# A change to a kernel

A Trainium2 kernel in raw Bass. Each change is traced through the code before it is run; then its result is given, and at the end why.

## The inputs

From the reference program:

~~~python
D_MODEL = 1024
BATCH = 1
SEQ = 512
DEPTH = 2
GLA_HEADS = 4
GLA_DK = 64
GLA_DV = 128
GLA_RANK = 16
GLA_TAU = 16.0
GLA_CHUNK = 64
DIFF_HEADS = 4
DIFF_DH = 64
DIFF_DV = 2 * DIFF_DH
Q_BLOCK = 128
REL_BUCKETS = 32
REL_MAX_DIST = 128
N_GROUPS = 4
EXPERTS_PER_GROUP = 8
N_EXPERTS = N_GROUPS * EXPERTS_PER_GROUP
TOP_K = 2
D_EXPERT = D_MODEL // 2
RMS_EPS = 1e-6
GLA_QK_W = GLA_HEADS * GLA_DK
GLA_V_W = GLA_HEADS * GLA_DV
DIFF_QK_W = DIFF_HEADS * 2 * DIFF_DH
DIFF_V_W = DIFF_HEADS * DIFF_DV
IN_SPLITS = (GLA_QK_W, GLA_QK_W, GLA_V_W, GLA_V_W, GLA_RANK, GLA_RANK,
             DIFF_QK_W, DIFF_QK_W, DIFF_V_W, D_MODEL, D_MODEL)
D_IN = GLA_QK_W * 2 + GLA_V_W * 2 + GLA_RANK * 2 + DIFF_QK_W * 2 + DIFF_V_W + D_MODEL * 2
HEAD_DIM = 64
D_MIX = D_MODEL
N_Q_HEADS = 8
N_KV_HEADS = 2
GQA_GROUP = N_Q_HEADS // N_KV_HEADS
ATTN_W = N_Q_HEADS * HEAD_DIM
KV_W = N_KV_HEADS * HEAD_DIM
N_SG_HEADS = 4
SG_W = N_SG_HEADS * HEAD_DIM
SG_CHUNK = 128
N_CONV_GROUPS = 4
def setup_inputs(seed=0):
    out = dict(first_inputs(seed))
    for name, value in second_inputs(seed + 1).items():
        if name != "x":
            out[name + "_2"] = value
    return out
def setup_inputs(seed=0):
    import zlib
    import numpy as np
    out = dict(_drawn_inputs(seed))
    spreads = {}
    factors = {'gla_b_up': 4.742,
     'gla_norm_g': 3.679,
     'diff_qnorm_g': 7.592,
     'diff_knorm_g': 8.0,
     'diff_lambda': 5.028,
     'diff_subnorm_g': 3.385,
     'b_router_group': 8.0,
     'b_router_expert': 5.876,
     'norm1_g_2': 3.873,
     'q_norm_g_2': 8.0,
     'k_norm_g_2': 8.0,
     'sg_norm_g_2': 8.0,
     'norm2_g_2': 5.01}
    for name, (base, spread) in spreads.items():
        noise = np.random.default_rng([zlib.crc32(name.encode()), seed]).standard_normal(out[name].shape)
        drawn = base * np.exp(spread * noise) if base else spread * noise
        out[name] = __import__('jax').numpy.asarray(drawn.astype(out[name].dtype))
    for name, factor in factors.items():
        out[name] = (out[name] * factor).astype(out[name].dtype)
    return out
~~~

## The kernel

This version passes the check below. Parts that the changes do not touch are left out, as marked.

~~~python
import math
from contextlib import ExitStack
import numpy as np
import concourse.bass as bass
from concourse import mybir
ALU = mybir.AluOpType
ACT = mybir.ActivationFunctionType
F32R = mybir.dt.float32r
F32 = mybir.dt.float32
I32 = mybir.dt.int32
AX_X = mybir.AxisListType.X
P = 128
D = 1024
KD = D // P
SEQ = 512
NT = SEQ // P
DEPTH = 2
EPS = 1e-6
CH = 64
NCH = SEQ // CH
GQK, GV, RANK = 256, 512, 16
BUCKETS, HEADS = 32, 4
NEXP, NGRP, EPG = 32, 4, 8
# ... lines 24 to 31 left out
NOWHERE = 4096.0
# ... lines 33 to 39 stand in the diff
BLOCKS = NEXP + EXTRA
# ... lines 41 to 59 left out
    def __init__(self, sem, per, credit=0):
        self.sem, self.per, self.credit, self.given = sem, per, credit, 0
    def more(self, k=1):
        self.given += k
        return k
    def at(self, step, n):
        return step * self.per + (self.credit + n)
# ... lines 67 to 69 left out
        self.order, self.done, self.freed = order, done, freed
        count, last, self.nth, self.banks, self.priors = {}, {}, {}, {}, {}
# ... lines 72 to 83 left out
    def by(self, name):
        return self.freed[self.order[self.index[name]][1]]
    def freed_at(self, step, name):
        return self.by(name).at(step, self.nth[name])
# ... lines 88 to 111 left out
    for tile, sums in KEYS_VALUES:
        t += [(tile, "A")] + [(name, "A") for name in sums]
# ... lines 114 to 155 left out
PAIRS = 4 * NT
# ... lines 157 to 159 left out
def filled(j):
    return [FILL[j][0]] if j in FILL and FILL[j][2] == 3 else []
def values_of(j):
    return (j - 6) // 4 if j >= 6 and j % 4 == 2 else None
# ... lines 164 to 183 stand in the diff
    for i in range(KF):
        t += [(("ug", i), "V", (2 * i + 2) % 8), (("uv", i), "V", (2 * i + 3) % 8)]
    t += [(("dn", m), "V", (2 * KF + 2 + m) % 8) for m in range(KD)]
# ... lines 187 to 204 left out
        self.at = {b[0]: n for n, b in enumerate(blocks)}
# ... lines 206 to 211 left out
        before = [last for _, last, s, _ in self.blocks[:n] if s == self.slot(name)]
# ... lines 213 to 222 left out
def program(nc, ctx, inp, out):
# ... lines 224 to 227 left out
    psum = ctx.enter_context(nc.psum_tensor("psum", [P, 8, 512], F32))
    xT = sb("xT", [P, KD, SEQ])
    at = nc.sbuf_base
    hT = sb("hT", [P, KD, SEQ])
    h_low = nc.alloc_sbuf_tensor_at("s_h_low", [P, KD, SEQ], F32R, offset=at)
    at = nc.sbuf_base
# ... lines 234 to 237 left out
    at = nc.sbuf_base
# ... lines 239 to 241 left out
    at = nc.sbuf_base
    T = sb("temps", [P, 4, 512])
    rank_high = nc.alloc_sbuf_tensor_at("s_rank_high", [P, 512], F32R, offset=at + 2048)
    at = nc.sbuf_base
    aT = sb("aT", [P, 2, NT, P])
    aT_high = nc.alloc_sbuf_tensor_at("s_aT_high", [P, 2, 512], F32R, offset=at)
    ident = sb("ident", [P, P])
# ... lines 249 to 252 left out
    at = nc.sbuf_base
    keep = sb("keep", [P, SEQ])
    keep_high = nc.alloc_sbuf_tensor_at("s_keep_high", [P, 512], F32R, offset=at)
    at = nc.sbuf_base
# ... lines 257 to 260 left out
    par = sb("par", [P, 160])
    mod = sb("mod", [P, 48])
    at = nc.sbuf_base
# ... lines 264 to 328 left out
    bq, bk, bv = U[:, 0:4], U[:, 4:6], U[:, 6].rearrange("p (t c) -> p t c", t=NT)
    su, sv = U[:, 7:9], U[:, 9:11].rearrange("p a (t c) -> p (a t) c", c=256)
    cb, cc = U[:, 11:13], U[:, 13:15]
    cos_t, sin_t, sv_raw = U[:, 15], U[:, 16], U[:, 15:17]
    bp = U[:, 17:21]
# ... lines 334 to 341 left out
    few = lamv
    squares_1 = [U[:, 22 + k, :] for k in range(4)] + [T[:, k, :] for k in range(4)]
# ... lines 344 to 354 stand in the diff
    hid_hi = [units_high[:, k, :] for k in range(6)] + [aT_high[:, 0, :], aT_high[:, 1, :], keep_high[:, :], wup_high[:, :], cact_high[:, :]]
    hid_hi += [hid_low[:, k, :] for k in range(KF - EARLY)]
    hid_lo = [h_low[:, k, :] for k in range(KD)] + [slot_rows_low[:, k, :] for k in range(KD)] + [hid_low[:, 16 + k, :] for k in range(6)]
    up_rows = [hid_low[:, k, :] for k in range(KD)], [hid_low[:, KD + k, :] for k in range(KD)]
    PA = {"b_ada": 0, "n1": 48, "n2": 56, "bup": 64, "gn": 68, "sub": 69, "qn": 70, "kn": 71}
    NPA = 72
    PB = {"f0": 0, "f1": 44, "f2": 88, "n1": 132, "n2": 140, "qn": 148, "kn": 149, "cw": 150}
# ... lines 362 to 365 left out
    def sig(name, per, credit=0):
        return Signal(sem(name), per, credit)
    TA = Tickets(ta, sig("a_tickets_done", len(ta)),
                 {"V": sig("a_freed_by_vector", counts(ta, "V"), 2 * NT - 1), "A": sig("a_freed_by_scalar", counts(ta, "A"))})
    TB = Tickets(tb, sig("b_tickets_done", len(tb), len(tb)),
                 {"V": sig("b_freed_by_vector", counts(tb, "V"), KD), "A": sig("b_freed_by_scalar", counts(tb, "A"))})
# ... lines 372 to 424 left out
    m_scattered = [sem(f"m_scattered{u}") for u in range(2)]
# ... lines 426 to 432 stand in the diff
    inverse_made = sig("b_inverse_roots", 3)
    squares_added = sig("b_squares_added", 2)
    h_low_b = sig("b_h_low", 2 * KD)
    head_squared_b = sig("b_head_squared", 5)
    query_made = sig("b_query_made", 4)
    sv_squared = sig("b_sv_squared", NT)
    sv_mean = sig("b_sv_mean", 1)
    sv_normed = sig("b_sv_normed", NT)
    max_negated_b = sig("b_negated_max", PAIRS)
    sums_inverted = sig("b_sums_inverted", 4)
    gated, convolved = sig("b_gated", 2), sig("b_convolved", 2)
# ... lines 444 to 462 left out
    def tok(t, n=1):
        return slice(t * P, (t + n) * P)
# ... lines 465 to 671 left out
                    pool.wait_ge(TA.by(("L", NT * (h - 1) - 1, 1)).sem, TA.freed_at(l, ("L", NT * (h - 1) - 1, 1)))
# ... lines 673 to 676 left out
            pool.wait_ge(TA.done.sem, TA.done_at(l, ("L", HEADS * NT - 1, 1)))
# ... lines 678 to 729 left out
            pool.wait_ge(TB.freed["V"].sem, TB.freed["V"].at(l, 0))
# ... lines 731 to 742 left out
                    pool.wait_ge(TB.done.sem, TB.done_at(l, ("par", 1)))
# ... lines 744 to 746 left out
    def _(pe):
# ... lines 748 to 777 left out
            pe.wait_ge(TA.freed["V"].sem, l * TA.freed["V"].per + 1)
            def opened(name):
                prior = TA.prior(name)
                if prior:
                    pe.wait_ge(TA.by(prior).sem, TA.freed_at(l, prior))
                else:
                    pe.wait_ge(TA.freed["V"].sem, l * TA.freed["V"].per + max(TA.bank(name), 1))
                return psum[:, TA.bank(name), :]
            def done(last):
                last.then_inc(TA.done.sem, TA.done.more())
# ... lines 788 to 792 left out
            def block_parts(name):
                n = SPLIT_A.index(name)
                pe.wait_ge(weights_high_a.sem, weights_high_a.at(l, n + 1))
                pe.wait_ge(weights_low_a.sem, weights_low_a.at(l, n + 1))
                return slot_parts(4 + n % 2), slot_parts(RA.slot(name))
# ... lines 798 to 995 left out
                        pe.wait_ge(TA.by(("T", j)).sem, TA.freed_at(l, ("T", j)))
# ... lines 997 to 1140 left out
        with pe.Fori(0, DEPTH) as l:
            pe.wait_ge(TB.freed["V"].sem, TB.freed["V"].at(l, 0))
            def opened(name):
                prior = TB.prior(name)
                if prior:
                    pe.wait_ge(TB.by(prior).sem, TB.freed_at(l, prior))
                return psum[:, TB.bank(name), :]
            def done(last):
                last.then_inc(TB.done.sem, TB.done.more())
            def block_parts(name):
                n = SPLIT_B.index(name)
                pe.wait_ge(weights_high.sem, weights_high.at(l, n + 1))
                k = KF if name[0] == "dn" else KD
                return (*(parts[:, s, 0:size_b(name)].rearrange("p (k n) -> p k n", k=k) for s in (4 + n % 2, RB.slot(name))), n)
# ... lines 1155 to 1163 left out
            h_rows = tuple([x[:, k, :] for k in range(KD)] for x in h_parts)
# ... lines 1165 to 1169 left out
            def first_tiles(names, w, cols, norm, rows=h_rows, between=(None, None)):
                outs = [opened(name) for name in names]
                for k in range(KD):
                    pe.wait_ge(h_high_b.sem, h_high_b.at(l, KD * norm + k + 1))
                    for o, c0 in zip(outs, cols):
                        mm(o, w[0][:, k, c0:c0 + P], rows[0][k], k == 0, False)
                if between[0]:
                    between[0]()
                for o, c0 in zip(outs, cols):
                    term(o, w, c0, rows, 1, TERMS)
                if between[1]:
                    between[1]()
                pe.wait_ge(h_low_b.sem, h_low_b.at(l, KD * (norm + 1)))
                for o, c0 in zip(outs, cols):
                    done(term(o, w, c0, rows, 2, TERMS))
            def token_sums(name, added, norm):
                o = opened(name)
                pe.wait_ge(squares_added.sem, squares_added.at(l, norm + 1))
                for t in range(NT):
                    last = mm(o[:, t:t + 1], added[:, tok(t)], ones[:, 0:1], True, True)
                done(last)
# ... lines 1191 to 1203 left out
            def rope_swap(x):
                o = opened(("sw", x))
                if x == 0:
                    pe.wait_ge(rope_in.sem, rope_in.at(l, 3 * 16))
                raw = ("kk",) if x == 0 else ("q", x - 1)
                pe.wait_ge(TB.by(raw).sem, TB.freed_at(l, raw))
                done(mm(o, swap, T[:, 3, :] if x == 0 else bq[:, x - 1, :], True, True))
            pe.wait_ge(params_in_b.sem, params_in_b.at(l, 10 * 16))
# ... lines 1212 to 1222 stand in the diff
            o = opened(("vt",))
            pe.wait_ge(TB.by(("v",)).sem, TB.freed_at(l, ("v",)))
            for t in range(NT):
                last = pe.transpose(o[:, tok(t)], v_raw[:, tok(t)], ident[:])
            done(last)
            w = block_parts(("in", 0))
# ... lines 1229 to 1244 left out
            def weighted_values(i):
                o = opened(("pv", i))
                settle(pe)
                for c in range(2):
                    last_turned = ("T", NT * i + NT - 1, c)
                    pe.wait_ge(TB.by(last_turned).sem, TB.freed_at(l, last_turned))
                if i == 0:
                    pe.wait_ge(TB.by(("vt",)).sem, TB.freed_at(l, ("vt",)))
                for k in range(NT):
                    for c in range(2):
                        last = mm(o[64 * c:64 * c + 64, :], bv[:, k, 64 * (i // 2):64 * (i // 2) + 64], bwT[c][:, k, :], k == 0, k == NT - 1)
                done(last)
# ... lines 1257 to 1267 left out
            for j in range(PAIRS + 3):
                if j < PAIRS:
                    i, t = divmod(j, NT)
                    if t == 0:
                        pe.wait_ge(query_made.sem, query_made.at(l, i + 1))
                    if i % 2 == 0 and t == 0:
                        pe.wait_ge(TB.by(("k", i // 2)).sem, TB.freed_at(l, ("k", i // 2)))
                    banks = [opened(("L", j, c)) for c in range(2)]
# ... lines 1276 to 1281 stand in the diff
                    name, a, b = FILL[j]
                    w = block_parts(("in", 2 if name[0] in ("sv", "cb") else 3))
                    o = opened(name) if a == 0 else psum[:, TB.bank(name), :]
                    for n in range(a, b):
                        last = term(o, w, (256 if name[0] in ("cx", "cb") else 0) + P * name[1], h_rows, n)
                    if b == 3:
                        done(last)
                if j == PAIRS + 2:
                    w = block_parts(("wo", 0))
                    low_of_block(w)
                    outs = []
# ... lines 1293 to 1307 stand in the diff
                    if kind == "ws":
                        pe.wait_ge(tables_in.sem, tables_in.at(l, 6 * 16))
                        for h in range(4):
                            last = pe.transpose(o[:, tok(h)], wsr[:, h, :], ident[:])
                    elif kind == "svt":
                        x = BESIDE[j][1]
                        pe.wait_ge(TB.by(("sv", 1)).sem, TB.freed_at(l, ("sv", 1)))
# ... lines 1315 to 1362 left out
        pe.wait_ge(TB.freed["V"].sem, DEPTH * TB.freed["V"].per + KD)
# ... lines 1364 to 1368 left out
    def _(ve):
# ... lines 1370 to 1383 left out
        ve.memset(sc[:, 39:40], 0.0).then_inc(TA.freed["V"].sem, 2 * NT - 1)
        with ve.Fori(0, DEPTH) as l:
            linkA.given = 0
            def link(ins):
                ins.then_inc(linkA.sem, linkA.more())
                ve.wait_ge(linkA.sem, linkA.at(l, linkA.given))
            def done(name):
                ve.wait_ge(TA.done.sem, TA.done_at(l, name))
                return psum[:, TA.bank(name), :]
            def inverse_of_root(name):
                root = norm_roots[NORMS.index(name)]
                ve.wait_ge(TA.by(name).sem, TA.freed_at(l, name))
                link(ve.reciprocal(root, root))
                return root
# ... lines 1398 to 1401 left out
            def add_ada(j):
                o = done(("ada", j))[:, 0:P]
                if j in (0, 4):
                    ins = ve.tensor_copy(T[:, 0, 0:P], o)
                else:
                    ve.wait_ge(TA.by(("ada", j - 1)).sem, TA.freed_at(l, ("ada", j - 1)))
                    ins = ve.tensor_tensor(T[:, 0, 0:P], o, T[:, 0, 0:P], ALU.add)
# ... lines 1409 to 1417 left out
            ve.tensor_scalar(stat[:, 0:4], done(("n1",))[:, 0:4], 1.0 / D, EPS, ALU.mult, ALU.add).then_inc(TA.by(("n1",)).sem, TA.by(("n1",)).more())
# ... lines 1419 to 1422 left out
            ve.tensor_copy(par[:, 0:NPA], done(("par",))[:, 0:NPA]).then_inc(TA.by(("par",)).sem, TA.by(("par",)).more())
            ve.wait_ge(TA.by(("par",)).sem, TA.freed_at(l, ("par",)))
# ... lines 1425 to 1432 left out
                    ins.then_inc(TA.by(("nb",)).sem, TA.by(("nb",)).more())
# ... lines 1434 to 1544 left out
                        ve.wait_ge(TA.done.sem, TA.done_at(l, ("T", i - 2)))
# ... lines 1546 to 1551 left out
                                                                      ALU.add, ALU.max, sc[:, 8 + 2 * b + c:9 + 2 * b + c]).then_inc(TA.by(("L", i, c)).sem, TA.by(("L", i, c)).more())
                    ve.wait_ge(TA.by(("L", i, 1)).sem, TA.freed_at(l, ("L", i, 1)))
# ... lines 1554 to 1589 left out
            def add_square(k):
                ve.wait_ge(x_squared.sem, x_squared.at(l, NT + k + 1))
                ins = ve.tensor_tensor(U[:, 0, :], U[:, 0, :], U[:, k, :], ALU.add)
                if k < KD - 1:
                    link(ins)
                else:
                    ins.then_inc(squares_added_a.sem, squares_added_a.more())
# ... lines 1597 to 1605 left out
            ve.tensor_scalar(stat[:, 0:4], done(("n2",))[:, 0:4], 1.0 / D, EPS, ALU.mult, ALU.add).then_inc(TA.by(("n2",)).sem, TA.by(("n2",)).more())
# ... lines 1607 to 1766 left out
            for t in range(NT):
                if t < NT - 1:
                    add_rows(t + 1)
                for i in (2 * t, 2 * t + 1):
                    o = done(("yt", i))
                    for f in range(4):
                        k = 4 * (i % 2) + f
                        ins = ve.scalar_tensor_tensor(out=xT[:, k, tok(t)], in0=o[:, tok(f)], scalar=mod[:, 40 + k:41 + k], in1=xT[:, k, tok(t)], op0=ALU.mult, op1=ALU.add)
                    ins.then_inc(TA.by(("yt", i)).sem, TA.by(("yt", i)).more())
        ve.wait_ge(params_in.sem, (DEPTH + 1) * params_in.per)
        ve.wait_ge(TA.freed["V"].sem, DEPTH * TA.freed["V"].per + (2 * NT - 1))
        ve.memset(sc[:, 39:40], 0.0).then_inc(TB.freed["V"].sem, KD)
# ... lines 1779 to 1785 stand in the diff
                ins.then_inc(linkB.sem, linkB.more())
                ve.wait_ge(linkB.sem, linkB.at(l, linkB.given))
            def done(name):
                ve.wait_ge(TB.done.sem, TB.done_at(l, name))
                return psum[:, TB.bank(name), :]
            def inverse_of_root(which, sums):
# ... lines 1792 to 1813 stand in the diff
                ins = ve.tensor_tensor(squares[0], squares[0], squares[k], ALU.add)
                if k < KD - 1:
                    ins.then_inc(linkS, 1)
                    links[0] += 1
# ... lines 1818 to 1834 stand in the diff
                ve.wait_ge(TB.by(("sw", x)).sem, TB.freed_at(l, ("sw", x)))
                turned = ve.tensor_tensor(place, place, T[:, 2, :], ALU.add)
                if x == 0:
                    link(turned)
# ... lines 1839 to 1844 stand in the diff
                    inverse.then_inc(inverse_made.sem, inverse_made.more())
                    ve.tensor_tensor(T[:, 3, :], T[:, 3, :], done(("rk",)), ALU.mult).then_inc(TB.by(("rk",)).sem, TB.by(("rk",)).more())
                else:
                    link(inverse)
            for x in range(5):
                rope(x)
            def divide(i):
                o = done(("rb", i))
                ve.wait_ge(TB.by(("pv", i)).sem, TB.freed_at(l, ("pv", i)))
                ve.tensor_tensor(bq[:, i, :], bq[:, i, :], o, ALU.mult).then_inc(TB.by(("rb", i)).sem, TB.by(("rb", i)).more())
            for j in range(PAIRS + 3):
                if j < PAIRS:
                    i, t = divmod(j, NT)
                    b = 2 * (j % 2)
                    ve.wait_ge(TB.done.sem, TB.done_at(l, ("L", j, 1)))
                    link(ve.tensor_reduce(few[:, 152 + b:154 + b], psum[:, b:b + 2, :], AX_X, ALU.max))
                    r = 120 + 8 * i + 2 * t
                    ve.scalar_tensor_tensor(out=few[:, 156 + b:158 + b], in0=few[:, 152 + b:154 + b], scalar=-1.0, in1=few[:, r:r + 2],
                                            op0=ALU.mult, op1=ALU.mult).then_inc(max_negated_b.sem, max_negated_b.more())
                if j >= 4 and j % NT == 0:
                    i = j // NT - 1
# ... lines 1866 to 1885 stand in the diff
                    o = done(name)
                    ve.tensor_tensor(T[:, 2 + x, :].rearrange("p (t s) -> p t s", t=NT), o.rearrange("p (t s) -> p t s", t=NT),
                                     bsb[:, x:x + 1, :].to_broadcast([P, NT, P]), ALU.add).then_inc(TB.by(name).sem, TB.by(name).more())
                    ve.wait_ge(TB.by(name).sem, TB.freed_at(l, name))
                    ve.wait_ge(TB.by(("su", x)).sem, TB.freed_at(l, ("su", x)))
                    ve.tensor_tensor(su[:, x, :], T[:, 2 + x, :], su[:, x, :], ALU.mult).then_inc(gated.sem, gated.more())
                if j == PAIRS + 2:
# ... lines 1893 to 1899 stand in the diff
                    for t in range(NT):
                        ve.scalar_tensor_tensor(out=sv[:, t, :], in0=sv[:, t, :], scalar=few[:, 24 + t:25 + t], in1=gvb, op0=ALU.mult, op1=ALU.mult).then_inc(sv_normed.sem, sv_normed.more())
                if j in (4, 11):
# ... lines 1903 to 1908 stand in the diff
                if j == 15:
                    for x in range(2):
                        ve.wait_ge(TB.by(("cb", x)).sem, TB.freed_at(l, ("cb", x)))
                        ve.tensor_tensor(cb[:, x, :], T[:, x, :], cb[:, x, :], ALU.mult).then_inc(convolved.sem, convolved.more())
                for k in MIX_SPLIT.get(j, ()):
                    ve.wait_ge(mix_high.sem, mix_high.at(l, MIX_ORDER.index(k) + 1))
                    ve.tensor_tensor(h_low[:, k, :], mix[k], h_hi[:, k, :].bitcast(F32), ALU.subtract).then_inc(mix_low.sem, mix_low.more())
            for m in range(KD):
                ve.tensor_tensor(xT[:, m, :], done(("wo", m)), xT[:, m, :], ALU.add).then_inc(TB.by(("wo", m)).sem, TB.by(("wo", m)).more())
# ... lines 1918 to 1926 stand in the diff
            def low_hidden(k):
                ve.wait_ge(hidden_high.sem, hidden_high.at(l, k + 1))
                ve.tensor_tensor(hid_lo[k], hid[k], hid_hi[k].bitcast(F32), ALU.subtract).then_inc(hidden_low.sem, hidden_low.more())
# ... lines 1930 to 1944 left out
            for k in range(EARLY, KF):
# ... lines 1946 to 1955 stand in the diff
    @block.scalar
    def _(ae):
        def copy(o, i, scale=None):
            return ae.activation(o, i, ACT.Copy) if scale is None else ae.activation(o, i, ACT.Copy, scale=scale)
# ... lines 1960 to 1966 left out
        with ae.Fori(0, DEPTH) as l:
            settle(ae)
            before = ae.value_load(cells[0:1, 0:1], min_val=0, max_val=BLOCKS)
            def done(name):
                ae.wait_ge(TA.done.sem, TA.done_at(l, name))
                return psum[:, TA.bank(name), :]
            def squares(first, ready, rows=hT):
                for k in range(KD):
                    ready(k)
                    ae.activation(rows[:, k, :], xT[:, k, :], ACT.Square).then_inc(x_squared.sem, x_squared.more())
# ... lines 1977 to 1998 left out
                ae.wait_ge(TA.freed["V"].sem, l * TA.freed["V"].per + (2 * t + 1))
                ae.activation(hT[:, :, tok(t)], xT[:, :, tok(t)], ACT.Square).then_inc(x_squared.sem, x_squared.more())
            ae.wait_ge(TA.by(("n1",)).sem, TA.freed_at(l, ("n1",)))
# ... lines 2002 to 2008 left out
                    ae.wait_ge(TA.by(("nb",)).sem, TA.freed_at(l, ("nb",)))
# ... lines 2010 to 2088 left out
                    ae.wait_ge(TA.by(("L", 11, 1)).sem, TA.freed_at(l, ("L", 11, 1)))
# ... lines 2090 to 2097 left out
                        copy(wT[:, :, tok(j % NT)], o.rearrange("p (k s) -> p k s", k=NT)).then_inc(TA.by(("T", j)).sem, TA.by(("T", j)).more())
# ... lines 2099 to 2106 left out
                        ae.wait_ge(TA.by(("L", 15, 1)).sem, TA.freed_at(l, ("L", 15, 1)))
# ... lines 2108 to 2139 left out
            ae.wait_ge(TA.by(("n2",)).sem, TA.freed_at(l, ("n2",)))
# ... lines 2141 to 2151 left out
            def copy_x(number, u):
                ae.wait_ge(m_x_turned.sem, m_x_turned.at(number, u + 1))
                ae.wait_ge(m_in_read[1].sem, m_in_read[1].at(number, u - 1))
                for k in range(4):
                    for j in range(2):
                        slots, f = slice(P * k + CAP * j, P * k + CAP * j + CAP), 4 * j + k
                        ins = ae.activation(xsT[u % 2][:, k, CAP * j:CAP * j + CAP], psum[:, 2, slots], ACT.Identity,
# ... lines 2159 to 2185 left out
            for t in range(NT):
                for c in range(2):
                    rows = ys_rows[c * SEQ + t * P:c * SEQ + (t + 1) * P, :]
                    ae.dma_start(y01[t][c], rows).then_inc(y_loaded[t].sem, y_loaded[t].more(16))
        with ae.Fori(0, DEPTH) as l:
            def done(name):
                ae.wait_ge(TB.done.sem, TB.done_at(l, name))
                return psum[:, TB.bank(name), :]
# ... lines 2194 to 2203 stand in the diff
                last = {name: last for name, last, *_ in RB.blocks}[SPLIT_B[n - 2]]
                if n >= 2:
                    ae.wait_ge(TB.done.sem, TB.done_at(l, last))
# ... lines 2207 to 2219 stand in the diff
                name = ("kk",) if x == 0 else ("q", x - 1)
                o = done(name)
                if x >= 2:
                    ae.wait_ge(TB.done.sem, TB.done_at(l, ("ss", x - 2)))
                ae.activation(T[:, x % 2, :], o, ACT.Square).then_inc(head_squared_b.sem, head_squared_b.more())
                if x == 0:
                    take(name, T[:, 3, :], par[:, PB["kn"]:PB["kn"] + 1])
                else:
                    take(name, bq[:, x - 1, :], sc[:, 7:8])
# ... lines 2229 to 2244 stand in the diff
            head_root(1)
# ... lines 2246 to 2253 left out
            for j in range(PAIRS + 3):
                if j < PAIRS:
                    i, t = divmod(j, NT)
                    b = 2 * (j % 2)
                    ae.wait_ge(max_negated_b.sem, max_negated_b.at(l, j + 1))
                    for c in range(2):
                        if j >= 2:
                            ae.wait_ge(TB.done.sem, TB.done_at(l, ("T", j - 2, c)))
                        r = 120 + 8 * i + 2 * t + c
# ... lines 2263 to 2271 stand in the diff
                    i, t = divmod(j - 2, NT)
                    o = done(("T", j - 2, 0))
# ... lines 2274 to 2279 stand in the diff
                    x = BESIDE[j][1]
                    take(BESIDE[j], U[:, 9 + x, :])
                    ae.wait_ge(TB.by(BESIDE[j]).sem, TB.freed_at(l, BESIDE[j]))
                    for t in (2 * x, 2 * x + 1):
                        ae.activation(v_raw[:, 256 * (t % 2):256 * (t % 2) + 256], sv[:, t, :], ACT.Square, accum_out=few[:, 12 + t:13 + t]).then_inc(sv_squared.sem, sv_squared.more())
# ... lines 2285 to 2293 left out
                        ae.wait_ge(TB.done.sem, TB.done_at(l, ("cb", 1)))
                    if k < 4:
                        ae.wait_ge(TB.by(("rb", k)).sem, TB.freed_at(l, ("rb", k)))
# ... lines 2297 to 2306 left out
                copy(up_rows[0][k], xT[:, k, :], par[:, PB["n2"] + k:PB["n2"] + k + 1]).then_inc(h_high_b.sem, h_high_b.more())
# ... lines 2308 to 2333 left out
    for s, who in ((linkA, "A"), (linkB, "B")):
        assert s.given == LINKS[who], (who, s.given)
    for s in (TA.done, TB.done, router_scaled, token_roots, squares_added_a, selected_ahead, *TA.freed.values(), *TB.freed.values(), params_in, router_bias_in, mod_ready, x_squared, root_taken,
# ... lines 2337 to 2343 stand in the diff
_INS = ["x", "c", "w_ada", "b_ada", "norm1_g", "norm2_g", "w_in", "gla_w_up", "gla_b_up", "gla_norm_g", "diff_qnorm_g", "diff_knorm_g",
# ... lines 2345 to 2347 left out
def kernel(**inputs):
# ... lines 2349 to 2352 left out
    rope, swap = rope_tables()
    given = {name: np.ascontiguousarray(inputs[name]) for name in _INS}
    given.update(buckets=bucket_table(), rope=rope, swap=swap)
# ... lines 2356 to 2362 left out
~~~

## The check

Each version is built for the chip and then run in the instruction-level simulator with its race detector on. The run must end, and the outputs must be finite and agree with the reference within bounds. A version can fail by a data race, a semaphore race, a deadlock, NaN or inf, wrong values, a read of memory that it has not written, or a refusal by the build. The simulator fills memory that was never written with NaN and refuses most reads of bytes that still belong to an earlier tile.

## Change 1, to the kernel above

~~~diff
--- before.py
+++ after.py
@@ -33,7 +33,7 @@
 REL_W = 896
 REL_N = 1024
 SCRATCH = 6144
-LINKS = {"A": 185, "B": 78}
+LINKS = {"A": 185, "B": 81}
 CAP = 64
 EXTRA = 16
 EARLY = 11
@@ -164,20 +164,20 @@
 def spread_of(j):
     return values_of(j - 1) if j - 1 < PAIRS + 2 else None
 def order_b():
-    t = [(("par", 0), "V"), (("par", 1), "V"), (("n1",), "V"), (("nb", 0), "V")]
-    t += [(("kk",), "A"), (("su", 0), "A"), (("v",), "A"), (("ss", 0), "V"), (("sw", 0), "V"), (("su", 1), "A"), (("vt",), "A")]
+    t = [(("par", 0), "V"), (("par", 1), "V"), (("n1",), "V"), (("kk",), "A"), (("su", 0), "V"), (("v",), "A"), (("nb", 0), "A")]
+    t += [(("ss", 0), "V"), (("sw", 0), "V"), (("su", 1), "V"), (("vt",), "A")]
     t += [(("q", 0), "A"), (("rk",), "V"), (("q", 1), "A"), (("ss", 1), "V"), (("sw", 1), "V"), (("q", 2), "A"), (("ss", 2), "V"), (("sw", 2), "V")]
     t += [(("q", 3), "A"), (("ss", 3), "V"), (("sw", 3), "V"), (("k", 0), "A"), (("k", 1), "A"), (("ss", 4), "V"), (("sw", 4), "V")]
     for j in range(PAIRS + 3):
         if j < PAIRS:
             t += [(("L", j, c), "A", 2 * (j % 2) + c) for c in range(2)]
-        if spread_of(j) is not None:
-            t += [(("rb", spread_of(j)), "V", 6)]
-        t += [(name, "V" if name[0] == "cx" else "A", 7) for name in filled(j)]
         if values_of(j) is not None:
             t += [(("pv", values_of(j)), "A", 6)]
         if 2 <= j < PAIRS + 2:
             t += [(("T", j - 2, 0), "A", 4), (("T", j - 2, 1), "V", 5)]
+        if spread_of(j) is not None:
+            t += [(("rb", spread_of(j)), "V", 6)]
+        t += [(name, "A" if name[0] == "sv" else "V", 7) for name in filled(j)]
         if j in BESIDE:
             t += [(BESIDE[j], "V" if BESIDE[j][0] == "mix" else "A", 6)]
     t += [(("rb", 3), "V", 7)] + [(("wo", m), "V", m % 6) for m in range(KD)] + [(("n2",), "V", 6), (("nb", 1), "V", 7)]
@@ -344,11 +344,14 @@
     squares_2 = [U[:, 16 + k, :] for k in range(KD)]
     up_t = U[:, 22:26]
     hid = [hT[:, k, :] for k in range(KD)] + [slot_rows[:, k, :] for k in range(KD)] + [U[:, 16 + k, :] for k in range(6)]
+    token_factor_1 = keep[:]
+    eps_scaled = few[:, 192:196]
     product = [T[:, x, :] for x in range(2)]
     token_factor = T[:, 3, :]
     mix = [bq[:, i, :] for i in range(4)] + [su[:, i, :] for i in range(2)] + [cb[:, i, :] for i in range(2)]
     h_hi = parts[:, 3, :].rearrange("p (k s) -> p k s", k=KD)
     h_parts = (h_hi, h_low)
+    in_rows = [h_hi[:, k, :] for k in range(KD)], [h_low[:, k, :] for k in range(KD)]
     mix_parts = h_parts
     dq_hi = [hid_low[:, 8 + k, :] for k in range(HEADS)]
     dq_low = [units_high[:, 2 + k, :] for k in range(HEADS)]
@@ -426,7 +429,7 @@
     params_in_b = sig("b_params_in", 10 * 16, 10 * 16)
     tables_in = sig("b_tables_in", 6 * 16)
     rope_in = sig("b_rope_in", 3 * 16)
-    h_made_b, h_high_b = sig("b_h_made", KD - 1), sig("b_h_high", 2 * KD)
+    h_high_b = sig("b_h_high", 2 * KD)
     weights_high, weights_low = sig("b_weights_high", len(SPLIT_B)), sig("b_weights_low", len(SPLIT_B))
     x_squared_b = sig("b_x_squared", 2 * KD)
     root_taken_b = sig("b_root", 8)
@@ -1212,11 +1215,10 @@
             for c in range(2):
                 o = opened(("par", c))
                 done(pe.transpose(o[:, 0:NPB[c]], prow_b[c][0:NPB[c], :], ident[0:NPB[c], 0:NPB[c]]))
-            token_sums(("n1",), squares_1[0], 0)
+            w = block_parts(("in", 1))
+            first_tiles((("kk",), ("su", 0), ("v",)), w, (0, 256, P), 0, h_rows, (None, lambda: token_sums(("n1",), squares_1[0], 0)))
             pe.wait_ge(inverse_made.sem, inverse_made.at(l, 1))
             spread(("nb", 0), 8, 1)
-            w = block_parts(("in", 1))
-            first_tiles((("kk",), ("su", 0), ("v",)), w, (0, 256, P), 0)
             head_sums(0)
             rope_swap(0)
             fm_parts(("su", 1), w, 256 + P)
@@ -1276,6 +1278,15 @@
                     for c in range(2):
                         rows = slice(64 * c, 64 * c + 64)
                         done(mm(banks[c], bq[rows, i, tok(t)], bk[rows, i // 2, :], True, True))
+                if values_of(j) is not None and j < PAIRS + 2:
+                    weighted_values(values_of(j))
+                if 2 <= j < PAIRS + 2:
+                    for c in range(2):
+                        o = opened(("T", j - 2, c))
+                        pe.wait_ge(TB.by(("L", j - 2, c)).sem, TB.freed_at(l, ("L", j - 2, c)))
+                        for k in range(NT):
+                            last = pe.transpose(o[:, tok(k)], bp[:, 2 * (j % 2) + c, tok(k)], ident[:])
+                        done(last)
                 if spread_of(j) is not None:
                     spread_inverse(spread_of(j))
                 if j in FILL:
@@ -1293,15 +1304,8 @@
                     for m in range(AHEAD - 1):
                         outs.append(opened(("wo", m)))
                         output_part(outs[m], w, m, range(6))
-                if values_of(j) is not None:
+                if j == PAIRS + 2:
                     weighted_values(values_of(j))
-                if 2 <= j < PAIRS + 2:
-                    for c in range(2):
-                        o = opened(("T", j - 2, c))
-                        pe.wait_ge(TB.by(("L", j - 2, c)).sem, TB.freed_at(l, ("L", j - 2, c)))
-                        for k in range(NT):
-                            last = pe.transpose(o[:, tok(k)], bp[:, 2 * (j % 2) + c, tok(k)], ident[:])
-                        done(last)
                 if j in BESIDE:
                     kind = BESIDE[j][0]
                     o = opened(BESIDE[j])
@@ -1779,7 +1783,7 @@
         links = [0]
         for l in range(DEPTH):
             linkB.given = 0
-            for s in (TB.freed["V"], inverse_made, h_made_b, h_low_b, query_made, sv_mean, max_negated_b, sums_inverted, gated, convolved,
+            for s in (TB.freed["V"], inverse_made, h_low_b, query_made, sv_mean, max_negated_b, sums_inverted, gated, convolved,
                       sv_normed, mix_low, hidden_made, hidden_low, up_mixed):
                 s.given = 0
             def link(ins):
@@ -1792,22 +1796,9 @@
                 ve.tensor_scalar(few[:, 0:4], done(sums)[:, 0:4], 1.0 / D, EPS, ALU.mult, ALU.add).then_inc(TB.by(sums).sem, TB.by(sums).more())
                 ve.wait_ge(root_taken_b.sem, root_taken_b.at(l, 1 if which == 0 else 8))
                 ve.reciprocal(few[:, 8:12], few[:, 4:8]).then_inc(inverse_made.sem, inverse_made.more())
-            def norm(sums, gain):
-                name = ("nb", 0)
-                inverse_of_root(0, sums)
-                o = done(name)
-                for m in range(KD):
-                    ins = ve.scalar_tensor_tensor(out=hT[:, m, :], in0=xT[:, m, :], scalar=par[:, gain + m:gain + m + 1], in1=o, op0=ALU.mult, op1=ALU.mult)
-                    if m < KD - 1:
-                        ins.then_inc(h_made_b.sem, h_made_b.more())
-                    else:
-                        ins.then_inc(TB.by(name).sem, TB.by(name).more())
-                for m in range(KD):
-                    ve.wait_ge(h_high_b.sem, h_high_b.at(l, m + 1))
-                    ve.tensor_tensor(h_low[:, m, :], hT[:, m, :], h_hi[:, m, :].bitcast(F32), ALU.subtract).then_inc(h_low_b.sem, h_low_b.more())
-            def low_of_rows(m):
-                ve.wait_ge(h_high_b.sem, h_high_b.at(l, KD + m + 1))
-                ve.scalar_tensor_tensor(out=up_rows[1][m], in0=xT[:, m, :], scalar=par[:, PB["n2"] + m:PB["n2"] + m + 1], in1=up_rows[0][m].bitcast(F32),
+            def low_of_rows(which, rows, gain, m):
+                ve.wait_ge(h_high_b.sem, h_high_b.at(l, KD * which + m + 1))
+                ve.scalar_tensor_tensor(out=rows[1][m], in0=xT[:, m, :], scalar=par[:, gain + m:gain + m + 1], in1=rows[0][m].bitcast(F32),
                                         op0=ALU.mult, op1=ALU.subtract).then_inc(h_low_b.sem, h_low_b.more())
             def add_square(squares, l, norm, k):
                 ve.wait_ge(x_squared_b.sem, x_squared_b.at(l, KD * norm + k + 1))
@@ -1818,17 +1809,26 @@
                     ve.wait_ge(linkS, links[0])
                 else:
                     ins.then_inc(squares_added.sem, 1)
-            if l == 0:
-                for k in range(1, KD):
-                    add_square(squares_1, l, 0, k)
             for c in range(2):
                 ve.tensor_copy(par[:, 88 * c:88 * c + NPB[c]], done(("par", c))[:, 0:NPB[c]]).then_inc(TB.by(("par", c)).sem, TB.by(("par", c)).more())
             ve.wait_ge(TB.by(("par", 1)).sem, TB.freed_at(l, ("par", 1)))
             link(ve.tensor_scalar(sc[:, 7:8], par[:, PB["qn"]:PB["qn"] + 1], 0.125, None, ALU.mult))
-            norm(("n1",), PB["n1"])
+            for m in range(KD):
+                low_of_rows(0, in_rows, PB["n1"], m)
+            for k in range(1, KD):
+                add_square(squares_1, l, 0, k)
+            inverse_of_root(0, ("n1",))
+            link(ve.tensor_scalar(eps_scaled, few[:, 0:4], EPS, None, ALU.mult))
+            def scaled_by_token(name, place):
+                o = done(name)
+                ve.wait_ge(TB.by(("nb", 0)).sem, TB.freed_at(l, ("nb", 0)))
+                ve.tensor_tensor(place, o, token_factor_1, ALU.mult).then_inc(TB.by(name).sem, TB.by(name).more())
+            scaled_by_token(("su", 0), su[:, 0, :])
             def rope(x):
                 place = T[:, 3, :] if x == 0 else bq[:, x - 1, :]
-                ve.tensor_scalar(few[:, 32 + 8 * x:40 + 8 * x], done(("ss", x))[:, 0:8], 1.0 / 64, EPS, ALU.mult, ALU.add).then_inc(TB.by(("ss", x)).sem, TB.by(("ss", x)).more())
+                ve.scalar_tensor_tensor(out=few[:, 32 + 8 * x:40 + 8 * x].rearrange("p (t c) -> p t c", c=2), in0=done(("ss", x))[:, 0:8].rearrange("p (t c) -> p t c", c=2),
+                                        scalar=1.0 / 64, in1=eps_scaled.rearrange("p (t c) -> p t c", c=1).to_broadcast([P, NT, 2]),
+                                        op0=ALU.mult, op1=ALU.add).then_inc(TB.by(("ss", x)).sem, TB.by(("ss", x)).more())
                 o = done(("sw", x))
                 ve.tensor_tensor(T[:, 2, :], o, sin_t, ALU.mult).then_inc(TB.by(("sw", x)).sem, TB.by(("sw", x)).more())
                 link(ve.tensor_tensor(place, place, cos_t, ALU.mult))
@@ -1839,6 +1839,8 @@
                 else:
                     turned.then_inc(query_made.sem, query_made.more())
                     ve.wait_ge(query_made.sem, query_made.at(l, x))
+                if x == 0:
+                    scaled_by_token(("su", 1), su[:, 1, :])
                 ve.wait_ge(root_taken_b.sem, root_taken_b.at(l, 2 + x))
                 inverse = ve.reciprocal(few[:, 112 + 8 * x:120 + 8 * x], few[:, 72 + 8 * x:80 + 8 * x])
                 if x == 0:
@@ -1866,20 +1868,22 @@
                     a = 8 * (i % 2)
                     ve.wait_ge(TB.by(("L", j - 1, 1)).sem, TB.freed_at(l, ("L", j - 1, 1)))
                     ve.reciprocal(few[:, 176 + a:184 + a], few[:, 160 + a:168 + a]).then_inc(sums_inverted.sem, sums_inverted.more())
-                if spread_of(j) is not None:
-                    divide(spread_of(j))
-                for name in filled(j):
-                    if name[0] == "cx":
-                        x = name[1]
-                        o = done(name)
-                        ve.wait_ge(TB.by(("cc", x)).sem, TB.freed_at(l, ("cc", x)))
-                        ve.tensor_tensor(cc[:, x, :], cc[:, x, :], o, ALU.mult).then_inc(TB.by(name).sem, TB.by(name).more())
                 if 2 <= j < PAIRS + 2:
                     i, t = divmod(j - 2, NT)
                     o = done(("T", j - 2, 1))
                     if i and t == 0:
                         ve.wait_ge(TB.done.sem, TB.done_at(l, ("pv", i - 1)))
                     ve.tensor_copy(bwT[1][:, :, tok(t)], o.rearrange("p (k s) -> p k s", k=NT)).then_inc(TB.by(("T", j - 2, 1)).sem, TB.by(("T", j - 2, 1)).more())
+                if spread_of(j) is not None:
+                    divide(spread_of(j))
+                for name in filled(j):
+                    if name[0] in ("cc", "cb"):
+                        scaled_by_token(name, {"cc": cc, "cb": cb}[name[0]][:, name[1], :])
+                    if name[0] == "cx":
+                        x = name[1]
+                        o = done(name)
+                        ve.wait_ge(TB.by(("cc", x)).sem, TB.freed_at(l, ("cc", x)))
+                        ve.tensor_tensor(cc[:, x, :], cc[:, x, :], o, ALU.mult).then_inc(TB.by(name).sem, TB.by(name).more())
                 if j in BESIDE and BESIDE[j][0] == "mix":
                     x = BESIDE[j][1]
                     name = ("mix", x)
@@ -1893,7 +1897,7 @@
                     divide(3)
                 if j == 9:
                     ve.wait_ge(sv_squared.sem, sv_squared.at(l, NT))
-                    ve.tensor_scalar(few[:, 16:20], few[:, 12:16], 1.0 / 256, EPS, ALU.mult, ALU.add).then_inc(sv_mean.sem, sv_mean.more())
+                    ve.scalar_tensor_tensor(out=few[:, 16:20], in0=few[:, 12:16], scalar=1.0 / 256, in1=eps_scaled, op0=ALU.mult, op1=ALU.add).then_inc(sv_mean.sem, sv_mean.more())
                 if j == 10:
                     ve.wait_ge(root_taken_b.sem, root_taken_b.at(l, 7))
                     link(ve.reciprocal(few[:, 24:28], few[:, 20:24]))
@@ -1903,6 +1907,7 @@
                     x = int(j == 11)
                     w = [par[:, PB["cw"] + 2 * tap + x:PB["cw"] + 2 * tap + x + 1] for tap in range(3)]
                     ve.wait_ge(TB.by(("cx", x)).sem, TB.freed_at(l, ("cx", x)))
+                    link(ve.tensor_tensor(cc[:, x, :], cc[:, x, :], token_factor_1, ALU.mult))
                     link(ve.tensor_scalar(T[:, x, :], cc[:, x, :], w[1], None, ALU.mult))
                     link(ve.scalar_tensor_tensor(out=T[:, x, 1:SEQ], in0=cc[:, x, 0:SEQ - 1], scalar=w[0], in1=T[:, x, 1:SEQ], op0=ALU.mult, op1=ALU.add))
                     link(ve.scalar_tensor_tensor(out=T[:, x, 0:SEQ - 1], in0=cc[:, x, 1:SEQ], scalar=w[2], in1=T[:, x, 0:SEQ - 1], op0=ALU.mult, op1=ALU.add))
@@ -1918,9 +1923,9 @@
                 if m >= 2:
                     add_square(squares_2, l, 1, m - 1)
                 if m >= 1:
-                    low_of_rows(m - 1)
+                    low_of_rows(1, up_rows, PB["n2"], m - 1)
             add_square(squares_2, l, 1, KD - 1)
-            low_of_rows(KD - 1)
+            low_of_rows(1, up_rows, PB["n2"], KD - 1)
             inverse_of_root(1, ("n2",))
             ve.tensor_copy(token_factor, done(("nb", 1))).then_inc(TB.by(("nb", 1)).sem, TB.by(("nb", 1)).more())
             ve.wait_ge(TB.by(("nb", 1)).sem, TB.freed_at(l, ("nb", 1)))
@@ -1946,10 +1951,6 @@
                 low_hidden(k)
             for m in range(KD):
                 ve.tensor_tensor(xT[:, m, :], done(("dn", m)), xT[:, m, :], ALU.add).then_inc(TB.by(("dn", m)).sem, TB.by(("dn", m)).more())
-                if l < DEPTH - 1 and m >= 2:
-                    add_square(squares_1, l + 1, 0, m - 1)
-            if l < DEPTH - 1:
-                add_square(squares_1, l + 1, 0, KD - 1)
         for j in range(8):
             ve.wait_ge(out_turned, j + 1)
             ve.tensor_copy(flat(hT[:, 2 * (j // 2):2 * (j // 2) + 2])[:, 512 * (j % 2):512 * (j % 2) + 512], psum[:, j, :]).then_inc(out_copied, 1)
@@ -2194,10 +2195,6 @@
             def take_root(freed, out, mean):
                 ae.wait_ge(TB.by(freed).sem, TB.freed_at(l, freed))
                 ae.activation(few[:, out:out + mean[1]], few[:, mean[0]:mean[0] + mean[1]], ACT.Sqrt).then_inc(root_taken_b.sem, root_taken_b.more())
-            def squares(place, ready):
-                for k in range(KD):
-                    ready(k)
-                    ae.activation(place[k], xT[:, k, :], ACT.Square).then_inc(x_squared_b.sem, x_squared_b.more())
             def high_part(n):
                 s, size = RB.slot(SPLIT_B[n]), size_b(SPLIT_B[n])
                 ae.wait_ge(weights_in_b[s], RB.landed(l, SPLIT_B[n], ("up",)))
@@ -2207,13 +2204,6 @@
                 else:
                     ae.wait_ge(TB.done.sem, l * TB.done.per + (TB.index[last] + 1))
                 copy(parts[:, 4 + n % 2, 0:size], ring[:, s, 0:size]).then_inc(weights_high.sem, weights_high.more())
-            def h_high_part():
-                for k in range(KD):
-                    if k < KD - 1:
-                        ae.wait_ge(h_made_b.sem, h_made_b.at(l, k + 1))
-                    else:
-                        ae.wait_ge(TB.by(("nb", 0)).sem, TB.freed_at(l, ("nb", 0)))
-                    copy(h_hi[:, k, :], hT[:, k, :]).then_inc(h_high_b.sem, h_high_b.more())
             def take(name, place, scale=None):
                 copy(place, done(name), scale).then_inc(TB.by(name).sem, TB.by(name).more())
             def take_head(x):
@@ -2229,16 +2219,21 @@
             def head_root(x):
                 take_root(("ss", x), 72 + 8 * x, (32 + 8 * x, 8))
             high_part(0)
-            squares(squares_1, lambda k: ae.wait_ge(TB.freed["V"].sem, TB.freed["V"].at(l, k + 1 - KD)))
+            ae.wait_ge(TB.by(("par", 1)).sem, TB.freed_at(l, ("par", 1)))
+            for k in range(KD):
+                copy(h_hi[:, k, :], xT[:, k, :], par[:, PB["n1"] + k:PB["n1"] + k + 1]).then_inc(h_high_b.sem, h_high_b.more())
+            for k in range(KD):
+                ae.activation(squares_1[k], xT[:, k, :], ACT.Square).then_inc(x_squared_b.sem, x_squared_b.more())
             take_root(("n1",), 4, (0, 4))
-            h_high_part()
             high_part(1)
             take_head(0)
-            take(("su", 0), su[:, 0, :])
             take(("v",), v_raw)
+            take(("nb", 0), token_factor_1)
             head_root(0)
-            take(("su", 1), su[:, 1, :])
-            take(("vt",), bv[:, :, :].rearrange("p t c -> p (t c)"))
+            o = done(("vt",))
+            for t in range(NT):
+                ins = copy(bv[:, t, :], o[:, tok(t)], few[:, 8 + t:9 + t])
+            ins.then_inc(TB.by(("vt",)).sem, TB.by(("vt",)).more())
             high_part(2)
             take_head(1)
             take_head(2)
@@ -2263,9 +2258,6 @@
                         s = 160 + 8 * (i % 2) + 2 * t + c
                         ae.activation(bp[:, b + c, :], psum[:, b + c, :], ACT.Exp, bias=few[:, 156 + b + c:157 + b + c], scale=few[:, r:r + 1],
                                       accum_out=few[:, s:s + 1]).then_inc(TB.by(("L", j, c)).sem, TB.by(("L", j, c)).more())
-                for name in filled(j):
-                    if name[0] != "cx":
-                        take(name, {"cc": cc, "cb": cb, "sv": sv_raw}[name[0]][:, name[1], :])
                 if values_of(j) is not None:
                     take(("pv", values_of(j)), bq[:, values_of(j), :])
                 if 2 <= j < PAIRS + 2:
@@ -2274,6 +2266,9 @@
                     if i and t == 0:
                         ae.wait_ge(TB.done.sem, TB.done_at(l, ("pv", i - 1)))
                     copy(bwT[0][:, :, tok(t)], o.rearrange("p (k s) -> p k s", k=NT)).then_inc(TB.by(("T", j - 2, 0)).sem, TB.by(("T", j - 2, 0)).more())
+                for name in filled(j):
+                    if name[0] == "sv":
+                        take(name, sv_raw[:, name[1], :])
                 if j in BESIDE and BESIDE[j][0] == "ws":
                     take(("ws",), wsT.rearrange("p h c -> p (h c)"))
                 if j in BESIDE and BESIDE[j][0] == "svt":
@@ -2337,7 +2332,7 @@
               h_scaled, root_inverse, squares_summed, z_negabs, z_log, decay_summed, decay_exp, keys_queries_decayed, end_keys_made,
               head_squared, head_normed, lambda_dots, lambda_exp, max_negated, exps_made, weights_made, router_exp,
               router_diff, selected, routed, more_blocks, y_summed, h_high_a, h_low_a, weights_high_a, weights_low_a, params_in_b,
-              tables_in, rope_in, h_made_b, h_high_b, weights_high, weights_low, x_squared_b, root_taken_b, inverse_made, h_low_b,
+              tables_in, rope_in, h_high_b, weights_high, weights_low, x_squared_b, root_taken_b, inverse_made, h_low_b,
               head_squared_b, query_made, sv_squared, sv_mean, sv_normed, max_negated_b, sums_inverted, gated, convolved,
               mix_high, mix_low, up_centre, up_mixed, up_silu, hidden_made, hidden_high, hidden_low):
         assert s.given == s.per, (s.sem, s.given, s.per)
~~~

### Trace

1. The diff, hunk by hunk.
 - `LINKS["B"]` goes 78 to 81.
 - `order_b`: kk, su 0 and v now precede nb 0; su, cc and cb are freed by V, nb 0 by A; in the pair loop pv and T precede rb and the fills.
 - New views `token_factor_1 = keep[:]`, `eps_scaled = few[:, 192:196]`, `in_rows`; `h_made_b` goes.
 - PE: `first_tiles` runs before the n1 spread, with `token_sums` inside it; pv and T move ahead of rb and FILL.
 - Vector: `norm` becomes `low_of_rows(0, in_rows, ...)`; squares are added afterwards in every layer; `scaled_by_token`, scaled epsilon and an extra cc product are new.
 - Scalar: h_hi comes from xT times gain, then squares; nb 0 goes to keep; vt gets a per-token scale; only sv fills remain.

2. Ticket order at the start. PE completes par 0, par 1, then in `first_tiles` the callback completes n1 before `done(term(..., 2, ...))` for kk, su 0, v; then nb 0, ss 0, sw 0, su 1, vt. The list reads par 0, par 1, n1, kk, su 0, v, nb 0, ss 0, sw 0, su 1, vt: equal. kk is opened before n1, but completion tickets are counted at `done`.

3. Freed order. V: par 0, par 1, n1 in `inverse_of_root`, su 0, ss 0, sw 0, su 1 inside `rope(0)`, rk. The V entries of the list agree. A: kk, v, nb 0, vt, q 0. Scalar runs `take_head(0)`, v, nb 0, the vt loop, `take_head(1)`: equal. The vt loop increments on its fourth copy only; the Trainium skill states that the ScalarE queue is strict FIFO, so that increment follows the other three.

4. Is there a cycle at the start? PE's `first_tiles` waits for weight block 0 and h_high 1..8; Scalar supplies `high_part(0)` first and needs only par 1 freed for h_hi. PE then waits for squares_added, which needs Scalar's eight squares and V's eight low rows followed by seven adds. Those need only h_high and x_squared_b. V next waits for n1, released by the callback, and Scalar's root waits for V's n1 free. PE's final terms need h_low_b = 8, already given before n1. nb 0 needs inverse_made 1. V's su 0 product waits for A's nb 0, reached after kk and v. No arrow returns.

5. Are h_hi and h_low safe to write this early in layer 1? `h_low` is allocated at the base taken before hT, so it shares hT's bytes, as does `hid[0..7]`. V writes h_low after its own par copies, and par was transposed by PE after the dn matmuls of layer 0. V's dn adds waited for those matmuls too. Scalar's h_hi copies wait for par 1 freed, at l*per + 8 + 2, which carries the same order. The removed hT write had no remaining printed reader. xT was complete before that semaphore value, so the lost per-k waits are covered.

6. Squares live in U 22..25 and T 0..3. Could `take_head(0)` overwrite T 0 or T 3 while V still adds? `take_root(("n1",), ...)` waits for n1 freed, which follows squares_added and PE's sum. The overwrite is later. Layer 1's squares follow par 1 freed, hence V's last use of product and token_factor.

7. keep as a token factor: Scalar writes all 512 columns from bank nb 0 before V reads, by the wait on `TB.by(("nb", 0))` in `scaled_by_token`. Its other B use is `hid_hi[8]` through keep_high, written in the hidden phase after V's last factor use at the fills and j = 11. Layer 1's write follows PE's dn reads. Content and ownership agree.

8. `few[:, 192:196]`: previous columns reach 191 (184 + 8). The width of `lamv` is in left-out lines; nothing printed shows it to be too narrow. Writer: `link(ve.tensor_scalar(eps_scaled, few[:, 0:4], EPS...))`. Its input was written by V, whose n1 increment Scalar awaited before the root V then awaited, so the read is ordered. Readers follow the link's wait.

9. The numbers. few 0:4 holds m + eps = 1/r². For unscaled q the normaliser must be mean(q²) + eps/r² = mean(q²) + eps*(m + eps), which is the new formula. Shapes: psum 0:8 as [P,4,2] with (t, c), epsilon broadcast [P,4,1] to [P,4,2]; later columns are `8 * i + 2 * t + c`, the same order. One input is PSUM and one SBUF, legal by the Trainium skill's PSUM page, which allows at most one PSUM tensor input. sv uses columns 12 + t with epsilon column t. v is scaled after transposition by few 8 + t, token on partition; those bytes are ordered through inverse_made and nb 0.

10. The remaining scaled rows: su 0, su 1 and cb get r once. cc gets r, is multiplied by raw cx, and gets r again in the convolution block at j = 4 or 11: r² for a product of two projections. The cc product waits on cx freed and is linked before the taps. Added links: one epsilon and two convolution products, 78 + 3 = 81.

11. Pair loop. At j = 6, PE does L 6, pv 0, T 4, then fills; pv 0 needs T 3, freed at j = 5. Scalar waits for T 4 completed before rewriting bp for L 6, and PE reaches T 4 without needing exp 6: it needs L 4 freed. Scalar's bwT overwrite for T 4 waits pv 0 done. At j = 7 rb 0 follows T 5; V copies T 5 and then divides; its inverse was made at j = 4. At j = 18 T is absent and pv 3 follows the early wo pieces; those do not issue tickets. List and all three streams agree: A does L, pv, T, sv, beside; V does T, rb, cc/cb/cx, mix.

12. Could V's cc or cb fill stall the loop? V at j waits for a PE fill at j that follows T(j-2); PE's T(j-2, 1) needs V's release at j-1. It closes. sv_raw overlays cos and sin, but Scalar has awaited max_negated_b, issued after all five ropes.

13. `sc[:, 7:8]` reaches Scalar via n1 freed, issued after its link. par as a Copy scale is the form already used for `up_rows`. V keeps seven linkS adds per layer, with x_squared_b matching per-layer counts.

14. Weighing: no cycle, unordered pair, wrong scale or stale count was found. The riskiest new access is the early write of h_hi and h_low; it closes on `ae.wait_ge(TB.by(("par", 1)).sem, TB.freed_at(l, ("par", 1)))`. Residual doubt lies in the unseen width of lamv and left-out uses of keep. The forecast is that the version passes.

Verdict before the run: it passes the check (chance of passing: 85 in 100).

### Result

The version passed the check. It also gave the right result on a Trainium2 chip.

## Why change 1 passed

A near version failed with a data race:

~~~text
PsumBankConflict: PSUM bank conflict (core 0): PE WRITE(psum) and the earlier DVE READ(psum) both use PSUM bank 1, partitions 0-31, and nothing orders them: the earlier instruction is DVE instruction #1444 and engine PE is only synchronized with DVE instructions through #1443.
Prior Instruction I-11063 : DVE TensorTensor wait:S[b_freed_by_scalar]>=3 out=[dt.float32@s_units_set+4096:[[16384, 128], [1, 512]]] in=[dt.float32@psum_set+512:[[4096, 128], [1, 512]], dt.float32@s_keep_set:[[512, 128], [1, 512]]] op=AluOpType.mult  update:S[b_freed_by_vector]++1
[cut]
~~~

From that version to this one:

~~~diff
--- before.py
+++ after.py
@@ -1840,4 +1840,6 @@
                     turned.then_inc(query_made.sem, query_made.more())
                     ve.wait_ge(query_made.sem, query_made.at(l, x))
+                if x == 0:
+                    scaled_by_token(("su", 1), su[:, 1, :])
                 ve.wait_ge(root_taken_b.sem, root_taken_b.at(l, 2 + x))
                 inverse = ve.reciprocal(few[:, 112 + 8 * x:120 + 8 * x], few[:, 72 + 8 * x:80 + 8 * x])
@@ -1847,7 +1849,5 @@
                 else:
                     link(inverse)
-            rope(0)
-            scaled_by_token(("su", 1), su[:, 1, :])
-            for x in range(1, 5):
+            for x in range(5):
                 rope(x)
             def divide(i):
~~~

The place most easily broken is the freed count for ("su", 1). In `order_b`, Vector's freed names run par 0, par 1, n1, su 0, ss 0, sw 0, su 1, rk, so su 1 is Vector's 7th release of the layer and rk the 8th. The semaphore carries only a count, and PE's `opened` waits on `TB.freed_at(l, prior)`. This version calls `scaled_by_token(("su", 1), su[:, 1, :])` inside `rope(x)` at x == 0, before the product that frees rk, so the releases occur in list order.

The near version called it after `rope(0)`. There rk's product gave the 7th increment and su 1's the 8th, although both totals were unchanged. PE, waiting for su 1's 7th, was released by rk's.

The message fits: DVE #1444 reads `psum_set+512`, bank 1, multiplies by `s_keep_set`, and writes `s_units_set+4096`, which is U[:, 8], that is su[:, 1]. PE was synchronized only through #1443, likely the rk product. The PE write is not named; counting banks round-robin from par 0, likely ss 2 reuses bank 1. The rule comes from the code: where each name gives one increment, as here, the k-th increment must belong to the k-th name listed for that engine.

The trace in hindsight. Step 3 decided it: it set Vector's releases against the list and placed "su 1 inside rope(0), rk", which is exactly the order the near version lost.

Step 13 is false in "V keeps seven linkS adds per layer": k = 1 to 6 increment linkS, six per norm and twelve per layer, while the add at k = 7 increments `squares_added`. No conclusion depended on it.

Step 8 left the width of `lamv` open and step 14 left-out uses of keep; the pass settles both for the simulator, and the chip run gave the right result. Step 11 took from left-out lines that the early wo pieces "do not issue tickets"; the pass agrees with it.

To carry over. When a change moves which engine frees a tile, or where it does so, list that engine's increments in program order and match each to its place in the ticket list; equal totals do not show that a wait names the right release.
